# A change to a kernel

A Trainium2 kernel in raw Bass. Each change is traced through the code before it is run; then its result is given, and at the end why.

## The inputs

From the reference program:

~~~python
D_MODEL = 1024
BATCH = 1
SEQ = 512
DEPTH = 1
HEAD_DIM = 64
HEADS_PER_GROUP = 4
DILATED_GROUPS = ((128, 1), (512, 4), (2048, 16))
N_GROUPS = len(DILATED_GROUPS)
N_ATTN_HEADS = N_GROUPS * HEADS_PER_GROUP
ATTN_WIDTH = N_ATTN_HEADS * HEAD_DIM
ATTN_OUT_WIDTH = HEADS_PER_GROUP * HEAD_DIM
ROT_DIM = HEAD_DIM // 4
ROPE_THETA = 500000.0
BLOCK = 128
POOL_WINDOWS = (2, 4, 8, 16)
POOL_GROUP_WIDTH = 128
POOL_WIDTH = len(POOL_WINDOWS) * POOL_GROUP_WIDTH
N_BRANCHES = 2
IN_WIDTH = 3 * ATTN_WIDTH + POOL_WIDTH + N_BRANCHES * D_MODEL
D_FF = 2816
RMS_EPS = 1e-6
DEPTH_2 = 2
N_A_LAYERS = DEPTH_2 // 2
N_B_LAYERS = DEPTH_2 - N_A_LAYERS
RET_HEADS = 4
RET_QK_DIM = 256
RET_V_DIM = 512
RET_WIDTH = RET_HEADS * RET_V_DIM
RET_QK_WIDTH = RET_HEADS * RET_QK_DIM
RET_CHUNK = 128
ROPE_BASE = 10000.0
SB_HEADS = 8
SB_QK_DIM = 128
SB_V_DIM = 256
SB_QK_WIDTH = SB_HEADS * SB_QK_DIM
SB_WIDTH = SB_HEADS * SB_V_DIM
SB_BLOCK = 128
EPS = 1e-6
_drawn_inputs = setup_inputs
def setup_inputs(seed=0):
    out = dict(first_inputs(seed))
    for name, value in second_inputs(seed + 1).items():
        if name != "x":
            out[name + "_2"] = value
    return out
def setup_inputs(seed=0):
    import zlib
    import numpy as np
    out = dict(_drawn_inputs(seed))
    spreads = {}
    factors = {'ffn1_norm': 3.145,
     'mix_norm': 2.907,
     'pool_scale': 3.282,
     'ffn2_norm': 4.103,
     'ret_norm_post_2': 3.319,
     'kv_norm_2': 4.507,
     'sb_norm_pre_2': 4.259,
     'sb_norm_post_2': 4.973}
    for name, (base, spread) in spreads.items():
        noise = np.random.default_rng([zlib.crc32(name.encode()), seed]).standard_normal(out[name].shape)
        drawn = base * np.exp(spread * noise) if base else spread * noise
        out[name] = __import__('jax').numpy.asarray(drawn.astype(out[name].dtype))
    for name, factor in factors.items():
        out[name] = (out[name] * factor).astype(out[name].dtype)
    return out
~~~

## The kernel

This version passes the check below. Parts that the changes do not touch are left out, as marked.

~~~python
from contextlib import ExitStack, contextmanager
import numpy as np
import concourse.bass as bass
from concourse import mybir
F32 = mybir.dt.float32
F32R = mybir.dt.float32r
ALU = mybir.AluOpType
ACT = mybir.ActivationFunctionType
AX_X = mybir.AxisListType.X
P = 128
TOK = 512
D = 1024
DC = D // P
FF = 2816
FC = FF // P
BLK = P * P // P
SLAB = 16 * BLK
PARTS = 4
PART = SLAB // PARTS
RING = 2
BANKS = 4
EPS = 1e-6
NEG = -1e30
N_GROUPS, GROUP_HEADS, HEAD = 3, 4, 64
DIL = 4
UNITS = 2 * DIL
KEYS = TOK + 2 * P
POOL_WINDOWS = (2, 4, 8, 16)
PAD = max(POOL_WINDOWS)
# ... lines 30 to 35 stand in the diff
RET_SKIP = -(TB + RET_VC + 2) % BANKS
RET_BANKS = TB + RET_VC + 2 + RET_SKIP
RET_SEGS = 1 + TB + 2 * 2 + 2 * 2 + DC
GAINS = ["ffn1_norm", "mix_norm", "ffn2_norm", "final_norm", "ret_norm_pre_2", "ret_norm_post_2",
         "kv_norm_2", "sb_norm_pre_2", "sb_norm_post_2"]
class Count:
    def __init__(self):
        self.k, self.turn, self.per = 0, None, 0
    def at(self, extra=0):
        return self.k + extra if self.turn is None else self.turn * self.per + (self.k + extra)
    def landed(self):
        first = 16 * (self.k // RING + 1)
        return first if self.turn is None else self.turn * (16 * self.per // RING) + first
    def next(self, by=1):
        self.k += by
        return self.at()
@contextmanager
def loop(eng, times, *steps):
    with eng.Fori(0, times) as i:
        begin = [c.k for c, _ in steps]
        for c, per in steps:
            c.turn, c.per = i, per
        yield i
        for (c, per), k in zip(steps, begin):
            assert c.k == k + per, (c.k - k, per)
            c.turn, c.k = None, k + per * times
def block_kernel(nc, dram, out):
    with ExitStack() as ctx:
        def sb(name, shape, dt=F32, scope=ctx):
            return scope.enter_context(nc.sbuf_tensor(name, shape, dt))
        def sem(name):
            return ctx.enter_context(nc.semaphore(name))
# ... lines 68 to 74 left out
        tmp = sb("tmp", [P, 6 * TOK])
# ... lines 76 to 90 left out
        signs = tmp[:, 4 * TOK:4 * TOK + 3 * P].rearrange("p (k c) -> p k c", k=3)
        o_unit = tmp[:, 3 * TOK:5 * TOK].rearrange("p (k q) -> p k q", q=P)
        diag = tmp[:, 5 * TOK:5 * TOK + 2 * P].rearrange("p (k q) -> p k q", q=P)
        def t(i, width=TOK):
            return tmp[:, i * TOK:i * TOK + width]
# ... lines 96 to 99 left out
        def by_rows(v):
            return v.rearrange("p k q -> p (k q)")
# ... lines 102 to 148 left out
        with ExitStack() as scope:
            y_sb = sb("y_sb", [P, DC, TOK], F32, scope)
# ... lines 151 to 156 left out
            s_gate = sb("s_gate", [P, SB_VC, TOK], F32, scope)
            so_hi = sb("so_hi", [P, SB_VC, TOK], F32R, scope)
            so_lo = sb("so_lo", [P, SB_VC, TOK], F32R, scope)
            gain_rows = sb("gain_rows", [P, D], F32, scope)
            sq_tok = sb("sq_tok", [P, TB], F32, scope)
            std_tok = sb("std_tok", [P, TB], F32, scope)
            rstd_tok = sb("rstd_tok", [P, TB], F32, scope)
# ... lines 164 to 167 left out
            with ExitStack() as inner:
                h_tok = sb("h_tok", [P, DC, TOK], F32, inner)
# ... lines 170 to 173 left out
        raw_landed = [sem(f"raw_landed{i}") for i in range(RING)]
        const_landed = sem("const_landed")
        x_landed = [sem(f"x_landed{c}") for c in range(DC)]
        mix_landed = sem("mix_landed")
        ret_landed = sem("ret_landed")
        out_landed = sem("out_landed")
        const_ready = sem("const_ready")
        w_hi_ready = sem("w_hi_ready")
        w_ready = sem("w_ready")
        w_part_ready = sem("w_part_ready")
        seg_done = sem("seg_done")
        acc_free = sem("acc_free")
        att_full = sem("att_full")
        att_free = sem("att_free")
        fn_ready = sem("fn_ready")
        prob_ready = sem("prob_ready")
        rden_ready = sem("rden_ready")
        diag_ready = sem("diag_ready")
        turned = sem("turned")
        stage_ready = sem("stage_ready")
        mixed = sem("mixed")
        val_ready = sem("val_ready")
        hi_ready = sem("hi_ready")
        op_ready = sem("op_ready")
        sq_ready = sem("sq_ready")
        ssq_ready = sem("ssq_ready")
        dve_step = sem("dve_step")
        h_ready = sem("h_ready")
        gains_landed = sem("gains_landed")
        y_clear = sem("y_clear")
# ... lines 204 to 210 stand in the diff
        def _(sp):
            n = Count()
            def fetch(src, cols=SLAB):
                sp.wait_ge(w_ready, n.at(1))
                slot = n.k % RING
                sp.dma_start(raw[:, slot, 0:cols], src).then_inc(raw_landed[slot], 16)
                n.next()
            def ffn(name):
                with loop(sp, FC // 2, (n, 2)) as i:
                    for j in range(2):
                        fetch(dram[name + "_up"][2 * i + j])
                with loop(sp, DC, (n, 2)) as i:
                    for j in range(2):
                        fetch(dram[name + "_down"][2 * i + j], FC // 2 * BLK)
            ffn("ffn1")
            for g in range(N_GROUPS):
                fetch(dram["mix_qk"][0, g])
            for i in range(2):
                fetch(dram["mix_pool"][i])
            for j in range(2):
                fetch(dram["mix_v"][j])
            fetch(dram["pool_w"], 4 * BLK)
            for g in range(N_GROUPS):
                fetch(dram["mix_qk"][1, g])
            fetch(dram["mix_v"][2])
            with loop(sp, DC // 4, (n, 6)) as i:
# ... lines 237 to 240 left out
            with loop(sp, DC // 4, (n, 2)) as i:
                for j in range(2):
                    fetch(dram["mix_out"][2 * i + j])
            ffn("ffn2")
            for j in range(2):
                fetch(dram["ret_head"][0, j])
            with loop(sp, RET_HEADS - 1, (n, 8)) as i:
                for j in range(2, 6):
                    fetch(dram["ret_head"][i, j])
                for j in range(2):
                    fetch(dram["ret_head"][i + 1, j])
                for j in range(2):
                    fetch(dram["ret_out"][i, j])
            for j in range(2, 6):
                fetch(dram["ret_head"][RET_HEADS - 1, j])
            for j in range(2):
                fetch(dram["ret_out"][RET_HEADS - 1, j])
            fetch(dram["sb_v"][0])
            fetch(dram["sb_kq"][0])
            fetch(dram["sb_g"][0])
            fetch(dram["sb_kq"][1])
            fetch(dram["sb_v"][1])
            with loop(sp, SB_HEADS // 2 - 1, (n, 8)) as i:
                for j in range(2):
                    fetch(dram["sb_g"][2 * i + (j + 1)])
                    fetch(dram["sb_out"][2 * i + j])
                    fetch(dram["sb_kq"][2 * i + (j + 2)])
                    fetch(dram["sb_v"][2 * i + (j + 2)])
# ... lines 269 to 278 stand in the diff
        def _(pool):
            pool.dma_start(gains[:], dram["gains"]).then_inc(gains_landed, 16)
            for dst, name in ((pool_scale, "pool_scale"), (ident, "ident"), (mean_d, "mean_d"),
                              (mean_v, "mean_v"), (diag_neg, "diag_neg"), (signs, "signs")):
                pool.dma_start(dst if name == "signs" else dst[:], dram[name]).then_inc(const_landed, 16)
            pool.wait_ge(seg_done, FFN_SEGS)
            for dst, name in ((rope_a, "rope_a"), (band, "band"), (classes, "classes"), (rcount, "rcount"), (fold, "fold")):
                pool.dma_start(dst[:], dram[name]).then_inc(mix_landed, 16)
            pool.wait_ge(seg_done, 2 * FFN_SEGS + MIX_SEGS)
            for dst, name in ((rope_b, "rope_b"), (decay, "decay")):
                pool.dma_start(dst[:], dram[name]).then_inc(ret_landed, 16)
# ... lines 290 to 300 stand in the diff
            val, turn, inv = Count(), Count(), Count()
            def prep(cols=SLAB, seg=0):
                slot = n.k % RING
                act.wait_ge(raw_landed[slot], n.landed())
                if s.k:
                    act.wait_ge(seg_done, s.at(seg))
                nc.scalar.activation(w_hi[:, slot, 0:cols], raw[:, slot, 0:cols], ACT.Copy).then_inc(w_hi_ready, 1)
                n.next()
            def prep_part(i):
                slot, cols = n.k % RING, slice(PART * i, PART * (i + 1))
                if i == 0:
                    act.wait_ge(raw_landed[slot], n.landed())
                    act.wait_ge(seg_done, s.at())
                nc.scalar.activation(w_hi[:, slot, cols], raw[:, slot, cols], ACT.Copy).then_inc(
                    w_hi_ready if i == PARTS - 1 else w_part_ready, 1)
                if i == PARTS - 1:
                    n.next()
            def split_val(dst, src):
                act.wait_ge(val_ready, val.next())
                nc.scalar.activation(dst, src, ACT.Copy).then_inc(hi_ready, 1)
            def split_acc(dst, src, seg):
                act.wait_ge(seg_done, s.at(seg))
                nc.scalar.activation(dst, src, ACT.Copy).then_inc(hi_ready, 1)
            def std_of(skip=0, bias=eps, dst=5):
                bank = b.k % BANKS
                act.wait_ge(att_full, b.next(1 + skip))
                nc.scalar.activation(t(dst), att[:, bank, :], ACT.Sqrt, bias=bias[:]).then_inc(fn_ready, 1)
# ... lines 328 to 331 left out
            def weigh(dst, c, gain):
                c = bass.ds(c, 1)
                nc.scalar.activation(dst[:, c, :], h[:, c, :], ACT.Copy, scale=gain[:, c]).then_inc(hi_ready, 1)
            def ffn(next_gain):
# ... lines 336 to 349 left out
                with loop(act, DC // 4, (n, 8), (s, 8), (u, 4), (hr, 4)) as i:
                    for j in range(4):
                        for half in range(2):
# ... lines 353 to 355 left out
                        act.wait_ge(h_ready, hr.next())
# ... lines 357 to 391 left out
            def split_values(dst, o, row, view):
                act.wait_ge(seg_done, s.next())
                for j in range(2):
                    k = 2 * o + j
                    ins = nc.scalar.activation(dst(k), view(acc[:, u.k % BANKS, 256 * j:256 * j + 256]), ACT.Copy, scale=r_tok[:, row + k:row + k + 1])
                ins.then_inc(hi_ready, 1)
                u.next()
            def exps(k):
# ... lines 400 to 402 left out
                nc.scalar.activation(tmp[:, at:at + KEYS], tmp[:, at:at + KEYS], ACT.Exp,
                                     bias=neg_max[:, k:k + 1],
                                     accum_out=den[:, k:k + 1]).then_inc(prob_ready, 1)
            def normalizer(k):
                act.wait_ge(rden_ready, inv.next())
                nc.scalar.activation(diag[:, k % 2, :], ident[:], ACT.Copy, scale=rden[:, k:k + 1]).then_inc(diag_ready, 1)
            def mix_values(j, o):
                heads = slice(GROUP_HEADS * j, GROUP_HEADS * (j + 1))
# ... lines 411 to 437 left out
            for i in range(4):
# ... lines 439 to 444 left out
                split_val(pool_hi[:, i, :], tmp[:, 3 * (PAD + TOK):3 * (PAD + TOK) + TOK])
# ... lines 446 to 495 left out
            def ret_v():
                for k in range(TB):
                    act.wait_ge(seg_done, s.next())
                    nc.scalar.activation(rv_hi[:, k, :], acc[:, u.k % BANKS, :], ACT.Copy, scale=r_tok[:, k:k + 1]).then_inc(hi_ready, 1)
# ... lines 500 to 562 left out
            for c in range(DC):
                act.wait_ge(h_ready, hr.next())
# ... lines 565 to 588 left out
            z, e = tmp[:, 0:TRI_COLS], tmp[:, TRI_COLS:2 * TRI_COLS]
            def sb_soft():
                b.next(TB)
                act.wait_ge(val_ready, val.next())
                nc.scalar.activation(e, e, ACT.Exp).then_inc(act_step, 1)
                act.wait_ge(act_step, step.next())
                nc.scalar.activation(e, e, ACT.Ln, bias=1.0).then_inc(fn_ready, 1)
                split_val(sp_hi[:], e)
            def sb_weights():
                act.wait_ge(att_free, b.next(TB) + BANKS)
                nc.scalar.activation(e, z, ACT.Exp).then_inc(act_step, 1)
                act.wait_ge(act_step, step.next())
                nc.scalar.activation(sp_hi[:], e, ACT.Copy).then_inc(hi_ready, 1)
            def sb_gated():
                for d in range(SB_VC):
                    act.wait_ge(att_free, b.next() + BANKS)
                    nc.scalar.activation(so_hi[:, d, :], s_gate[:, d, :], ACT.Copy).then_inc(hi_ready, 1)
            def take_turned(first, end):
                for j in range(first, end):
                    act.wait_ge(h_turned, j + 1)
                    nc.scalar.activation(h_tok[:, j, :], att[:, b.k % BANKS, :], ACT.Copy).then_inc(h_tok_ready, 1)
                    b.next()
            def sb_body(first, last):
                prep()
                sb_soft()
                s.next(2)
                if not first:
                    prep()
                for o in range(2):
                    act.wait_ge(acc_free, u.next() + BANKS)
                    nc.scalar.activation(s_gate[:, o, :], s_gate[:, o, :], ACT.Silu).then_inc(fn_ready, 1)
                if not first:
                    s.next(DC)
                    u.next(DC)
                sb_weights()
                if last:
                    take_turned(0, TB)
                    nc.scalar.activation(std_tok[:, 0:1], eps[:], ACT.Sqrt, bias=eps[:]).then_inc(act_step, 1)
                    step.next()
                else:
                    sb_kq()
                sb_gated()
                if not last:
                    sb_v()
            step = Count()
            sb_start()
            sb_body(True, False)
            with loop(act, SB_HEADS // 2 - 1, (n, 8), (s, 28), (u, 28), (b, 2 * (2 * TB + SB_VC)),
                      (val, 4), (step, 4)):
# ... lines 638 to 644 stand in the diff
                nc.scalar.activation(tmp[:, at:at + 2 * TOK], by_rows(y_sb[:, 2 * m:2 * m + 2, :]), ACT.Square,
                                     accum_out=sq_tok[:, m:m + 1]).then_inc(act_step, 1)
# ... lines 647 to 654 stand in the diff
            fn, hi, step, sq, prob, mix, op, squared, part = (Count() for _ in range(9))
            tt = nc.vector.tensor_tensor
            stt = nc.vector.scalar_tensor_tensor
            def prep(cols=SLAB):
                slot = n.k % RING
                dve.wait_ge(w_hi_ready, n.at(1))
                tt(w_lo[:, slot, 0:cols], raw[:, slot, 0:cols], w_hi[:, slot, 0:cols].bitcast(F32), ALU.subtract).then_inc(w_ready, 1)
                n.next()
            def prep_part(i):
                slot, cols = n.k % RING, slice(PART * i, PART * (i + 1))
                if i < PARTS - 1:
                    dve.wait_ge(w_part_ready, part.next())
                else:
                    dve.wait_ge(w_hi_ready, n.at(1))
                ins = tt(w_lo[:, slot, cols], raw[:, slot, cols], w_hi[:, slot, cols].bitcast(F32), ALU.subtract)
                if i == PARTS - 1:
                    ins.then_inc(w_ready, 1)
                    n.next()
            def link(ins):
                ins.then_inc(dve_step, 1)
                dve.wait_ge(dve_step, step.next())
            def low(dst, src, hi_part, done=op_ready):
                dve.wait_ge(hi_ready, hi.next())
                tt(dst, src, hi_part.bitcast(F32), ALU.subtract).then_inc(done, 1)
                if done is op_ready:
                    op.next()
            def settle():
                dve.wait_ge(op_ready, op.at())
            def add_square(src, first, weight=None):
                if first:
                    tt(ssq[:], src, src, ALU.mult).then_inc(ssq_ready, 1)
                else:
                    dve.wait_ge(ssq_ready, sq.at())
                    link(tt(t(4), src, src, ALU.mult))
                    if weight is not None:
                        stt(gsq[:], t(4), weight, gsq[:], ALU.mult, ALU.add)
                    tt(ssq[:], ssq[:], t(4), ALU.add).then_inc(ssq_ready, 1)
                sq.next()
            def sum_square(c):
# ... lines 694 to 696 left out
                else:
                    dve.wait_ge(ssq_ready, sq.at())
                    tt(ssq[:], ssq[:], t(c % 4), ALU.add).then_inc(ssq_ready, 1)
# ... lines 700 to 704 left out
            def weigh(dst, c, gain, hi_part):
                c = bass.ds(c, 1)
                dve.wait_ge(hi_ready, hi.next())
                stt(dst[:, c, :], h[:, c, :], gain[:, c], hi_part[:, c, :].bitcast(F32), ALU.mult, ALU.subtract).then_inc(op_ready, 1)
# ... lines 709 to 712 left out
            def split_values(dst, hi_part, o, row, view):
                dve.wait_ge(hi_ready, hi.next())
                for j in range(2):
                    k = 2 * o + j
                    ins = stt(dst(k), view(acc[:, u.k % BANKS, 256 * j:256 * j + 256]), r_tok[:, row + k:row + k + 1], hi_part(k).bitcast(F32), ALU.mult, ALU.subtract)
# ... lines 718 to 720 left out
            def ffn(next_gain, weights=None):
# ... lines 722 to 737 left out
                if weights is not None:
                    link(nc.vector.memset(gsq[:], 0.0))
                nc.vector.memset(ssq[:], 0.0).then_inc(ssq_ready, 1)
                sq.next()
                with loop(dve, DC // 4, (n, 8), (s, 8), (u, 4), (step, 4), (sq, 4), (hr, 4), (hi, 4), (op, 4)) as i:
                    for j in range(4):
# ... lines 744 to 747 left out
                        stt(t(5), acc[:, u.k % BANKS, :], 0.5, rstd[:], ALU.mult, ALU.mult).then_inc(acc_free, 1)
                        dve.wait_ge(acc_free, u.next() + BANKS)
                        tt(h[:, c, :], h[:, c, :], t(5), ALU.add).then_inc(h_ready, 1)
                        dve.wait_ge(h_ready, hr.next())
# ... lines 752 to 769 left out
            def rope_split(o):
                cols = slice(o * TOK, (o + 1) * TOK)
# ... lines 772 to 776 left out
            def rope_done(g, o, split_after):
# ... lines 778 to 781 left out
                tt(t(o), t(o), t(2 + o), ALU.add).then_inc(val_ready, 1)
                low(qk_lo[:, o, g, :], t(o), qk_hi[:, o, g, :])
            def qk(last):
                for g in range(N_GROUPS):
                    for o in range(2):
                        if o == 0:
                            prep()
                            if g == 0 and not last:
                                rstd_of()
                                tt(rope_a[:, 0, :], rope_a[:, 0, :], rstd[:], ALU.mult)
                                link(tt(rope_a[:, 1, :], rope_a[:, 1, :], rstd[:], ALU.mult))
# ... lines 793 to 798 left out
            def scores(k):
                at = KEYS * (k % 2)
                dve.wait_ge(att_full, b.next(2))
                stt(tmp[:, at:at + TOK], att[:, (b.k - 2) % BANKS, :], HEAD ** -0.5, band[:, DIL - 1 - k // 2:DIL - 1 - k // 2 + TOK],
                    ALU.mult, ALU.add)
                stt(tmp[:, at + TOK:at + KEYS], att[:, (b.k - 1) % BANKS, 0:KEYS - TOK], HEAD ** -0.5,
                    classes[:].rearrange("p g c -> p (g c)"), ALU.mult, ALU.add).then_inc(att_free, 2)
                dve.wait_ge(att_free, b.at(BANKS))
                nc.vector.tensor_reduce(neg_max[:, k:k + 1], tmp[:, at:at + KEYS], AX_X, ALU.max,
                                        negate=True).then_inc(val_ready, 1)
            def mix_values(j, o):
                heads = slice(GROUP_HEADS * j, GROUP_HEADS * (j + 1))
# ... lines 811 to 819 left out
            def attend(a):
                def low_probs(k):
                    bank = u.k + 2 * k
                    high, rest = (turned_probs[:, k % 2, :, i, :] for i in range(2))
                    dve.wait_ge(hi_ready, hi.next())
                    tt(rest[:, 0:TB, :], by_blocks(acc[:, bank % BANKS, :]), high[:, 0:TB, :].bitcast(F32), ALU.subtract)
                    dve.wait_ge(hi_ready, hi.next())
                    tt(rest[:, TB:, :], by_blocks(acc[:, (bank + 1) % BANKS, 0:KEYS - TOK]),
                       high[:, TB:, :].bitcast(F32), ALU.subtract).then_inc(stage_ready, 1)
                low_probs(0)
                for k in range(UNITS):
# ... lines 831 to 838 left out
                    nc.vector.tensor_reduce(o_unit[:, k, :], by_part.rearrange("p (s q) -> p q s", s=2), AX_X,
                                            ALU.add).then_inc(acc_free, 2)
# ... lines 841 to 844 left out
            for i, window in enumerate(POOL_WINDOWS):
# ... lines 846 to 850 left out
                rows = [tmp[:, k * width:(k + 1) * width] for k in range(3)]
                settle()
                link(nc.vector.memset(tmp[:, 0:3 * width].rearrange("p (k c) -> p k c", k=3)[:, :, 0:PAD], 0.0))
                dve.wait_ge(seg_done, s.next())
                tt(rows[0][:, PAD:], acc[:, u.k % BANKS, :], rstd[:], ALU.mult).then_inc(acc_free, 1)
                dve.wait_ge(acc_free, u.next() + BANKS)
                src, reach = rows[0], 1
                while reach < window:
                    dst = rows[2] if src is rows[1] else rows[1]
                    link(tt(dst[:, PAD:], src[:, PAD:], src[:, PAD - reach:width - reach], ALU.add))
                    src, reach = dst, 2 * reach
                diff = tmp[:, 3 * width:3 * width + TOK]
                link(stt(diff, src[:, PAD:], 1.0 / window, rows[0][:, PAD:], ALU.mult, ALU.subtract))
                link(tt(diff[:, 0:PAD], src[:, PAD:2 * PAD], rcount[:, i, :], ALU.mult))
                tt(diff[:, 0:PAD], diff[:, 0:PAD], rows[0][:, PAD:2 * PAD], ALU.subtract).then_inc(val_ready, 1)
# ... lines 866 to 906 left out
            with loop(dve, DC // 4, (n, 6), (s, 16), (u, 16), (fn, 8), (hi, 4), (op, 4), (step, 4)) as i:
                for j in range(2):
# ... lines 909 to 915 left out
                    for k in range(2):
# ... lines 917 to 924 left out
                        link(ins)
                        tt(t(2 * k), t(2 * k), t(2 * k + 1), ALU.add).then_inc(val_ready, 1)
# ... lines 927 to 929 left out
            with loop(dve, DC // 4, (n, 2), (s, 4), (u, 4), (step, 4), (sq, 4), (hi, 4), (op, 4)) as i:
                for j in range(2):
                    prep()
                    for o in range(2):
                        c = 4 * i + (2 * j + o)
                        dve.wait_ge(seg_done, s.next())
                        tt(h[:, c, :], acc[:, u.k % BANKS, :], h[:, c, :], ALU.add).then_inc(acc_free, 1)
# ... lines 937 to 943 left out
            link(nc.vector.tensor_scalar(mean_eps[:], mean_d[:], EPS, None, ALU.mult))
# ... lines 945 to 955 left out
            def rope_sums(o, since=0):
                dve.wait_ge(acc_free, u.at(BANKS - since))
                tt(t(0), t(0), t(1), ALU.subtract).then_inc(val_ready, 1)
                tt(t(2), t(2), t(3), ALU.add).then_inc(val_ready, 1)
                for c in range(RET_KC):
                    low(rqk_lo[:, o, c, :], t(2 * c), rqk_hi[:, o, c, :])
            def ret_v():
                for k in range(TB):
                    dve.wait_ge(hi_ready, hi.next())
                    stt(rv_lo[:, k, :], acc[:, u.k % BANKS, :], r_tok[:, k:k + 1], rv_hi[:, k, :].bitcast(F32),
# ... lines 966 to 981 left out
            def outputs(first, end, last):
                for c in range(first, end):
# ... lines 984 to 987 left out
                    tt(y_ret[:, c, :], part, y_ret[:, c, :], ALU.add).then_inc(val_ready, 1)
                    if last and c:
                        sum_square(c - 1)
            def ret_body(head, last):
# ... lines 992 to 998 left out
                for m in range(TB):
                    cols = slice(TRI_AT[m], TRI_AT[m] + TRI[m])
# ... lines 1001 to 1003 left out
                for j in range(DC // RET_HEADS):
                    c = bass.ds(DC // RET_HEADS * head + j, 1)
                    ins = stt(h[:, c, :], h[:, c, :], final[:, c], r_final[:].unsqueeze(1), ALU.mult, ALU.mult)
                link(ins)
# ... lines 1008 to 1013 left out
                link(tt(t(4), r_out[:, 0, :], r_out[:, 1, :], ALU.add))
                link(tt(t(4), t(4), r_out[:, 2, :], ALU.add))
                tt(t(4), t(4), r_out[:, 3, :], ALU.add).then_inc(op_ready, 1)
# ... lines 1017 to 1051 left out
            for o in range(2):
                prep()
                if o == 0:
# ... lines 1055 to 1057 left out
                    link(tt(rope_b[:, 1, :], rope_b[:, 1, :], rstd[:], ALU.mult))
# ... lines 1059 to 1066 left out
            def post_norm(y, gain):
                rstd_of()
                for c in range(DC + 2):
                    if c < DC:
                        stt(t(c % 4), y[:, c, :], gains[:, gain, c:c + 1], rstd[:], ALU.mult, ALU.mult).then_inc(dve_step, 1)
                        step.next()
                    if 1 <= c <= DC:
                        dve.wait_ge(dve_step, step.at(-1 if c < DC else 0))
                        tt(h[:, c - 1, :], h[:, c - 1, :], t((c - 1) % 4), ALU.add).then_inc(h_ready, 1)
                        hr.next()
                    if c >= 2:
                        dve.wait_ge(h_ready, hr.at(-1 if c <= DC else 0))
# ... lines 1079 to 1096 left out
            def sb_start():
# ... lines 1098 to 1103 left out
                link(nc.vector.tensor_scalar(z_scale[:], r_tok[:, 0:TB], float(P) ** -0.5, None, ALU.mult))
                for o in range(2):
                    split_values(lambda k: sv_lo[:, k:k + 1, :], lambda k: sv_hi[:, k:k + 1, :], o, 0, whole_row)
            def sb_out(first, last):
                for c in range(first, last):
                    dve.wait_ge(seg_done, s.next())
                    tt(y_sb[:, c, :], acc[:, u.k % BANKS, :], y_sb[:, c, :], ALU.add).then_inc(acc_free, 1)
                    u.next()
            z, e = tmp[:, 0:TRI_COLS], tmp[:, TRI_COLS:2 * TRI_COLS]
# ... lines 1113 to 1116 left out
            def sb_body(first, last):
                settle()
                for m in range(TB):
                    bank = b.k % BANKS
                    dve.wait_ge(att_full, b.next())
                    stt(z[:, TRI_AT[m]:TRI_AT[m] + TRI[m]], att[:, bank, 0:TRI[m]], z_scale[:, m:m + 1], rstd[:, P * m:],
                        ALU.mult, ALU.mult).then_inc(att_free, 1)
                dve.wait_ge(att_free, b.at(BANKS))
                for m in range(TB):
                    diag = z[:, TRI_AT[m]:TRI_AT[m] + P]
                    ins = tt(diag, diag, diag_neg[:], ALU.add)
                link(ins)
                stt(e, z, -1.0, z, ALU.mult, ALU.min).then_inc(val_ready, 1)
# ... lines 1130 to 1134 left out
                stt(e, z, 0.0, e, ALU.max, ALU.add).then_inc(val_ready, 1)
                if not first:
                    sb_out(0, 2)
# ... lines 1138 to 1141 left out
                if not first:
                    sb_out(2, 4)
                    prep()
                if not first and not last:
                    sb_out(4, DC)
# ... lines 1147 to 1150 left out
                    tt(zm, zm, att[:, (b.k - 1) % BANKS, 0:TRI[m]], ALU.subtract).then_inc(
                        att_free, 1 + TB if last and m == TB - 1 else 1)
                if last:
                    b.next(TB)
                    sb_out(DC // 2, DC - 1)
                low(sp_lo[:], e, sp_hi[:])
                if last:
                    sb_out(DC - 1, DC)
                else:
                    sb_kq()
                for d in range(SB_VC):
                    dve.wait_ge(att_full, b.next())
                    dve.wait_ge(fn_ready, fn.next())
                    tt(s_gate[:, d, :], s_gate[:, d, :], att[:, (b.k - 1) % BANKS, :], ALU.mult).then_inc(att_free, 1)
                    if last:
                        low(so_lo[:, d, :], s_gate[:, d, :], so_hi[:, d, :])
                if not last:
                    for d in range(SB_VC):
                        low(so_lo[:, d, :], s_gate[:, d, :], so_hi[:, d, :])
                if first:
                    link(nc.vector.memset(y_sb[:], 0.0))
                if not last:
                    sb_v()
            sb_start()
            sb_body(True, False)
            with loop(dve, SB_HEADS // 2 - 1, (n, 8), (s, 28), (u, 28), (b, 2 * (2 * TB + SB_VC)),
                      (fn, 2 * (1 + SB_VC)), (hi, 2 * (2 + SB_VC + 4)), (op, 2 * (2 + SB_VC)), (step, 2)):
# ... lines 1178 to 1201 stand in the diff
            op, sq, prob = Count(), Count(), Count()
            staged = Count()
            mm = nc.tensor.matmul
            def slab():
                pe.wait_ge(w_ready, n.at(RING + 1))
                slot = n.k % RING
                n.next()
                return lambda i, width=BLK: (w_hi[:, slot, i * width:(i + 1) * width],
                                             w_lo[:, slot, i * width:(i + 1) * width])
            def bank():
                pe.wait_ge(acc_free, u.at(1))
                u.next()
                return acc[:, (u.k - 1) % BANKS, :]
            def side_bank():
                pe.wait_ge(att_free, b.at(1))
                b.next()
                return att[:, (b.k - 1) % BANKS, :]
            def passes(dst, still, move, first, last):
                mm(dst, still[0], move[0], start=first, stop=False)
                mm(dst, still[0], move[1], start=False, stop=False)
                return mm(dst, still[1], move[0], start=False, stop=last)
            def joint(dst, still, move, first, last):
                mm(dst, still[0], move[0], start=first, stop=False, skip_group_check=True)
                mm(dst, still[0], move[1], start=False, stop=False, skip_group_check=True)
                return mm(dst, still[1], move[0], start=False, stop=last, skip_group_check=True)
            def project(w, first_block, x, chunks=DC, wait=None, dst=None):
                dst = bank() if dst is None else dst
# ... lines 1229 to 1233 left out
            def values(x, blocks, between={}):
                w = slab()
                for k in range(TB):
                    if k % 2 == 0:
                        dst = bank()
# ... lines 1239 to 1251 left out
            def pair(wait=None, between=None):
                w = slab()
                dst = bank(), bank()
# ... lines 1255 to 1263 left out
            def turn_rstd(blocks):
                dst = side_bank()
                for k, tokens in enumerate(blocks):
                    last = mm(dst[:, k:k + 1], rstd[:, tokens], ident[:, 0:1], start=True, stop=True)
                last.then_inc(att_full, 1)
            def ffn(adds, between):
# ... lines 1270 to 1279 left out
                with loop(pe, DC // 4, (n, 8), (u, 4)):
                    for j in range(4):
                        dst = bank()
                        for half in range(2):
                            w = slab()
                            k0 = half * FC // 2
# ... lines 1286 to 1295 left out
            plain = [slice(P * k, P * k + P) for k in range(TB)]
            strided = [slice(r, None, DIL) for r in range(DIL)]
# ... lines 1298 to 1300 left out
            def rotate(o):
                dst = side_bank()
                cols = slice(o * TOK, (o + 1) * TOK)
# ... lines 1304 to 1333 left out
            def scores(k):
                r, rows = k // 2, slice(HEAD * (k % 2), HEAD * (k % 2) + HEAD)
                for g in range(N_GROUPS):
                    if g < 2:
                        dst = side_bank()
                    keys = slice(None) if g == 0 else strided[r]
                    width = TOK if g == 0 else P
                    at = P if g == 2 else 0
                    last = passes(dst[:, at:at + width],
                                  (qk_hi[rows, 0, g, strided[r]], qk_lo[rows, 0, g, strided[r]]),
                                  (qk_hi[rows, 1, g, keys], qk_lo[rows, 1, g, keys]), True, True)
                last.then_inc(att_full, 2)
            def attend(a):
                def turn(k):
                    pe.wait_ge(diag_ready, prob.next())
                    dst = bank(), bank()
                    for i in range(KEYS // P):
                        at = KEYS * (k % 2) + P * i
                        last = mm(dst[i // TB][:, P * (i % TB):P * (i % TB) + P], tmp[:, at:at + P], diag[:, k % 2, :],
# ... lines 1353 to 1387 left out
            def pooled():
                w = slab()
                for i in range(4):
                    pe.wait_ge(op_ready, op.next())
                    passes(bank(), w(i), (pool_hi[:, i, :], pool_lo[:, i, :]), True, True).then_inc(seg_done, 1)
# ... lines 1393 to 1429 left out
            def ret_values(w, dst, half):
                for k in range(TB):
                    if not half:
                        dst.append(bank())
                    for i in range(DC // 2):
                        c = DC // 2 * half + i
                        ins = passes(dst[k], (x_hi[:, c, plain[k]], x_lo[:, c, plain[k]]), w(i, TOK), c == 0, c == DC - 1)
                    if half or k == TB - 1:
                        ins.then_inc(seg_done, 1)
            def ret_body(last):
# ... lines 1440 to 1454 left out
                for c in range(RET_VC):
                    dst = side_bank()
                    for m in range(TB):
                        cols = slice(TRI_AT[m], TRI_AT[m] + TRI[m])
# ... lines 1459 to 1496 left out
            def out_passes(dst, w, j, k):
                m, half = divmod(j, 2)
                return passes(dst, (so_hi[:, k, plain[m]], so_lo[:, k, plain[m]]), w(2 * k + half, TOK),
                              k == 0, k == SB_VC - 1)
            def sb_out(w, first, last):
                for j in range(first, last):
                    dst = bank()
                    for k in range(SB_VC):
                        done = out_passes(dst, w, j, k)
                    done.then_inc(seg_done, 1)
            def turn_h(first, end, taken):
                for j in range(first, end):
                    m, half = divmod(j, 2)
                    if taken:
                        pe.wait_ge(h_tok_ready, j - SB_VC + 1)
                    dst = side_bank()
                    for i in range(TB):
                        done = nc.tensor.transpose(dst[:, P * i:P * i + P], h[:, TB * half + i, plain[m]], ident[:])
                    done.then_inc(h_turned, 1)
            def sb_body(first, last):
# ... lines 1517 to 1521 left out
                if not first:
                    pe.wait_ge(op_ready, op.at())
                    w = slab()
                    sb_out(w, 0, DC // 2 if last else DC)
                pe.wait_ge(op_ready, op.next())
                for m in range(TB):
                    dst = side_bank()
                    for k in range(m, TB):
                        cols = slice(TRI_AT[k], TRI_AT[k] + TRI[k])
# ... lines 1531 to 1534 left out
                if last:
                    sb_out(w, DC // 2, DC)
                    turn_h(0, TB, False)
# ... lines 1538 to 1541 left out
                for d in range(SB_VC):
                    if last:
                        pe.wait_ge(h_tok_ready, d + 1)
                    dst = side_bank()
                    for m in range(TB):
                        cols = slice(TRI_AT[m], TRI_AT[m] + TRI[m])
# ... lines 1548 to 1552 left out
                op.next(SB_VC)
            def sb_start():
                wv = slab()
                keys, query, vals = bank(), bank(), [bank(), bank()]
                dst = side_bank()
                for _ in range(36):
                    mm(dst, ones_r[:], wv(0, TOK)[0], start=True, stop=True)
                w = slab()
                for c in range(DC):
                    pe.wait_ge(op_ready, op.at(c + 1))
                    done = passes(keys, w(c), (kv_hi[:, c, :], kv_lo[:, c, :]), c == 0, c == DC - 1)
                    if c == DC - 1:
                        done.then_inc(seg_done, 1)
                    for k in range(TB):
                        done = joint(vals[k // 2][:, 256 * (k % 2):256 * (k % 2) + 256],
                                     (kv_hi[:, c, plain[k]], kv_lo[:, c, plain[k]]), wv(c, 256),
                                     c == 0 and k % 2 == 0, c == DC - 1)
                        if c == DC - 1 and k % 2:
                            done.then_inc(seg_done, 1)
                op.next(DC)
                for c in range(DC):
                    pe.wait_ge(sq_ready, 2 * DC + c + 1)
                    done = mm(dst, mean_d[:], y_ret[:, c, :], start=c == 0, stop=c == DC - 1)
                done.then_inc(att_full, 1)
                project(w, DC, x, wait=op.k, dst=query)
                op.next(DC)
                pe.wait_ge(att_free, b.at(BANKS))
                turn_rstd(plain)
            sb_start()
            sb_body(True, False)
            with loop(pe, SB_HEADS // 2 - 1, (n, 8), (u, 28), (b, 2 * (2 * TB + SB_VC)), (op, 2 * (2 + SB_VC))):
                for j in range(2):
# ... lines 1585 to 1600 stand in the diff
def columns(w, first, width):
    return w[:, first:first + width].reshape(-1, P, width).transpose(1, 0, 2)
def lay_out(a):
    w = {}
    for f in ("ffn1", "ffn2"):
        up, lin = tiles(a[f + "_w1"][0]), tiles(a[f + "_w3"][0])
        w[f + "_up"] = np.stack([up, lin], 2).reshape(FC, P, SLAB)
        down = tiles(a[f + "_w2"][0]).reshape(DC, P, 2, FC // 2 * BLK)
        w[f + "_down"] = down.transpose(0, 2, 1, 3).reshape(2 * DC, P, FC // 2 * BLK)
    w_in = a["w_in"][0]
    heads = N_GROUPS * GROUP_HEADS * HEAD
    cols = tiles(w_in)
    qc = heads // P
    w["mix_qk"] = np.stack([np.stack([np.stack([cols[2 * g + c], cols[qc + 2 * g + c]], 1)
                                      for g in range(N_GROUPS)]) for c in range(2)]).reshape(2, N_GROUPS, P, SLAB)
    v_cols = columns(w_in, 2 * heads, heads).reshape(P, DC, N_GROUPS, 2, 2 * HEAD)
    w["mix_v"] = np.stack([v_cols[:, :, 0], v_cols[:, :, 1:, 0], v_cols[:, :, 1:, 1]]).reshape(N_GROUPS, P, SLAB)
    pc, gc = 3 * qc, 3 * qc + len(POOL_WINDOWS)
    w["mix_pool"] = cols[pc:gc].reshape(2, 2, P, DC * BLK).transpose(0, 2, 1, 3).reshape(2, P, SLAB)
    w["pool_w"] = a["pool_w"][0].transpose(1, 0, 2).reshape(P, 4 * BLK)
    w["mix_branch"] = np.concatenate([tiles(a["w_branch_attn"][0]), tiles(a["w_branch_pool"][0])], 2)
    w["mix_branch"] = w["mix_branch"].reshape(DC // 2, 2, P, 6 * BLK).transpose(0, 2, 1, 3).reshape(DC // 2, P, 12 * BLK)
    w["mix_gate"] = np.stack([cols[gc:gc + DC], cols[gc + DC:gc + 2 * DC]], 2).reshape(DC, P, SLAB)
    def pairs(c):
        return c.reshape(-1, 2, P, DC * BLK).transpose(0, 2, 1, 3).reshape(-1, P, SLAB)
    w["mix_out"] = pairs(tiles(a["w_out"][0]))
    r = a["ret_w_in_2"][0]
# ... lines 1628 to 1640 left out
    w["sb_kq"] = np.stack([kt[:SB_HEADS], st[:SB_HEADS]], 2).reshape(SB_HEADS, P, SLAB)
    w["sb_v"] = np.stack([columns(kv, SB_HEADS * P + 256 * i, 256) for i in range(SB_HEADS)]).reshape(SB_HEADS, P, SLAB)
    w["sb_g"] = pairs(st[SB_HEADS:])
    w["sb_out"] = a["sb_w_out_2"][0].reshape(SB_HEADS, SB_VC, P, D).transpose(0, 2, 1, 3).reshape(SB_HEADS, P, SLAB)
    w["gain_rows"] = np.broadcast_to(a["sb_norm_post_2"].reshape(1, D), (P, D))
# ... lines 1646 to 1649 left out
def constants():
# ... lines 1651 to 1654 left out
    half = HEAD // 8
    rot = np.zeros((P, P), f)
    for m in range(P):
        d = m % HEAD
        if d < half:
            rot[m + half, m] = -1
        elif d < 2 * half:
            rot[m - half, m] = 1
# ... lines 1663 to 1665 left out
    inv = (f(500000.0) ** (-np.arange(0, 2 * half, 2, dtype=f) / f(2 * half))).astype(f)
    cos, sin = np.ones((P, TOK), f), np.zeros((P, TOK), f)
    for m in range(P):
        if m % HEAD < 2 * half:
            ang = pos * inv[m % HEAD % half]
# ... lines 1671 to 1676 left out
    first = np.arange(1, PAD + 1, dtype=f)
# ... lines 1678 to 1701 left out
~~~

## The check

Each version is built for the chip and then run in the instruction-level simulator with its race detector on. The run must end, and the outputs must be finite and agree with the reference within bounds. A version can fail by a data race, a semaphore race, a deadlock, NaN or inf, wrong values, a read of memory that it has not written, or a refusal by the build. The simulator fills memory that was never written with NaN and refuses most reads of bytes that still belong to an earlier tile.

## Change 1, to the kernel above

~~~diff
--- before.py
+++ after.py
@@ -30,6 +30,7 @@
 RET_HEADS, RET_KC, RET_VC = 4, 2, 4
 SB_HEADS, SB_VC = 8, 2
 TB = TOK // P
+ADDED = 2
 TRI = [TOK - P * m for m in range(TB)]
 TRI_AT = [sum(TRI[:m]) for m in range(TB)]
 TRI_COLS = sum(TRI)
@@ -204,7 +205,8 @@
         h_turned = sem("h_turned")
         h_tok_ready = sem("h_tok_ready")
         gain_landed = sem("gain_landed")
-        y_gained = sem("y_gained")
+        h_stored = sem("h_stored")
+        y_scaled = sem("y_scaled")
         act_step = sem("act_step")
         block = ctx.enter_context(nc.Block())
         @block.sync
@@ -269,10 +271,14 @@
             fetch(dram["sb_g"][SB_HEADS - 1])
             fetch(dram["sb_out"][SB_HEADS - 2])
             fetch(dram["sb_out"][SB_HEADS - 1])
-            for c in range(DC):
-                sp.wait_ge(h_ready, 3 * DC + c + 1)
+            first, rest = slice(0, 2 * ADDED), range(2 * ADDED, DC)
+            sp.wait_ge(h_tok_ready, 2 * ADDED)
+            sp.dma_start(out[:, first, :], h_tok[:, first, :]).then_inc(h_stored, 16)
+            for k, c in enumerate(rest):
+                sp.wait_ge(h_ready, 3 * DC + k + 1)
                 sp.dma_start(out[:, c, :], h_tok[:, c, :]).then_inc(out_landed, 16)
-            sp.wait_ge(out_landed, 16 * DC)
+            sp.wait_ge(h_stored, 16)
+            sp.wait_ge(out_landed, 16 * (ADDED + len(rest)))
         FFN_SEGS = FC * 2 + DC * 2
         MIX_SEGS = 3 * 2 + 3 * 2 + 2 * 2 + 4 + 3 * 2 + DC * 4 + DC
         @block.gpsimd
@@ -290,11 +296,11 @@
             nc.gpsimd.memset(y_ret[:], 0.0).then_inc(y_clear, 1)
             pool.wait_ge(h_ready, 2 * DC + 1)
             pool.dma_start(gain_rows[:], dram["gain_rows"]).then_inc(gain_landed, 16)
-            pool.wait_ge(gain_landed, 16)
-            for m in range(TB - 1):
-                pool.wait_ge(act_step, 2 * SB_HEADS + 1 + m + 1)
+            pool.wait_ge(h_stored, 16)
+            for m in range(ADDED):
                 rows = slice(2 * m, 2 * m + 2)
-                nc.gpsimd.tensor_tensor(by_rows(y_sb[:, rows, :]), by_rows(y_sb[:, rows, :]), gain_rows[:], ALU.mult).then_inc(y_gained, 1)
+                pool.wait_ge(y_scaled, m + 1)
+                pool.dma_start(out[:, rows, :], y_sb[:, rows, :], accum_op=ALU.add).then_inc(out_landed, 16)
         @block.scalar
         def _(act):
             n, s, u, b = Count(), Count(), Count(), Count()
@@ -638,7 +644,7 @@
                 for j in range(2):
                     sb_body(False, False)
             sb_body(False, True)
-            take_turned(TB, TB + SB_VC)
+            take_turned(TB, DC)
             for m in range(TB):
                 act.wait_ge(acc_free, u.next(2) + BANKS)
                 at = 2 * TOK * (m % 2)
@@ -647,8 +653,6 @@
                 act.wait_ge(act_step, step.next())
                 nc.scalar.activation(std_tok[:, m:m + 1], sq_tok[:, m:m + 1], ACT.Sqrt, bias=eps[:],
                                      scale=1.0 / D).then_inc(fn_ready, 1)
-                if m == 0:
-                    take_turned(TB + SB_VC, DC)
         @block.vector
         def _(dve):
             n, s, u, b = Count(), Count(), Count(), Count()
@@ -1178,24 +1182,34 @@
                 for j in range(2):
                     sb_body(False, False)
             sb_body(False, True)
-            def finish(m, y):
+            def take_scale(m):
                 dve.wait_ge(fn_ready, fn.next())
                 link(nc.vector.reciprocal(rstd_tok[:, m:m + 1], std_tok[:, m:m + 1]))
-                dve.wait_ge(h_tok_ready, 2 * m + 2)
-                for half in range(2):
-                    row = h_tok[:, 2 * m + half, :]
-                    stt(row, y[:, TOK * half:TOK * half + TOK], rstd_tok[:, m:m + 1], row, ALU.mult, ALU.add).then_inc(h_ready, 1)
+            def rows_of(v, m):
+                return by_rows(v[:, 2 * m:2 * m + 2, :])
+            def scale(m):
+                take_scale(m)
+                stt(rows_of(y_sb, m), rows_of(y_sb, m), rstd_tok[:, m:m + 1], gain_rows[:], ALU.mult, ALU.mult).then_inc(y_scaled, 1)
+            def weigh_rows(m):
+                dve.wait_ge(acc_free, u.at(BANKS))
+                link(tt(rows_of(h, m), rows_of(y_sb, m), gain_rows[:], ALU.mult))
+            def finish(m):
+                take_scale(m)
+                for j in range(2 * m, 2 * m + 2):
+                    stt(h_tok[:, j, :], h[:, j, :], rstd_tok[:, m:m + 1], h_tok[:, j, :], ALU.mult, ALU.add).then_inc(h_ready, 1)
             settle()
-            last_gained = tmp[:, 4 * TOK:6 * TOK]
-            for m in range(TB):
-                sb_out(2 * m, 2 * m + 2)
-                if m:
-                    dve.wait_ge(y_gained, m)
-                    finish(m - 1, by_rows(y_sb[:, 2 * m - 2:2 * m, :]))
             dve.wait_ge(gain_landed, 16)
-            dve.wait_ge(acc_free, u.at(BANKS))
-            link(tt(last_gained, by_rows(y_sb[:, DC - 2:DC, :]), gain_rows[:], ALU.mult))
-            finish(TB - 1, last_gained)
+            dve.wait_ge(h_turned, DC)
+            sb_out(0, 4)
+            scale(0)
+            sb_out(4, 6)
+            scale(1)
+            weigh_rows(2)
+            sb_out(6, 8)
+            dve.wait_ge(h_tok_ready, DC)
+            finish(2)
+            weigh_rows(3)
+            finish(3)
         @block.tensor
         def _(pe):
             n, u, b = Count(), Count(), Count()
@@ -1585,16 +1599,16 @@
                     sb_body(False, False)
             sb_body(False, True)
             turn_h(TB, TB + SB_VC, True)
+            turn_h(TB + SB_VC, DC, False)
             w = slab()
-            dst = [bank() for _ in range(BANKS)]
+            dst = bank(), bank()
             for k in range(SB_VC):
                 pe.wait_ge(op_ready, op.at(k - SB_VC + 1))
-                for j in range(BANKS):
+                for j in range(2):
                     done = out_passes(dst[j], w, j, k)
                     if k == SB_VC - 1:
                         done.then_inc(seg_done, 1)
-            turn_h(TB + SB_VC, DC, False)
-            sb_out(w, BANKS, DC)
+            sb_out(w, 2, DC)
 def tiles(w):
     k, n = w.shape
     return w.reshape(k // P, P, n // P, P).transpose(2, 1, 0, 3)
~~~

### Trace

1. The diff, in order.
 - `ADDED = 2`, a constant.
 - Semaphore `y_gained` goes; `h_stored` and `y_scaled` come.
 - SP: one DMA of `h_tok` rows 0-3 into `out`, then rows 4-7 one at a time, with new counts on `h_ready`, `h_stored` and `out_landed`.
 - Pool: the three multiplies on `y_sb` go; two accumulating DMAs into `out` come.
 - ACT: `take_turned(TB, DC)` runs at once instead of in two parts.
 - DVE: new tail with `scale`, `weigh_rows` and `finish`; `h` rows 4-7 become scratch; `last_gained` in `tmp` goes.
 - PE: the last two `turn_h` groups move ahead of the output matmuls; the first output batch uses two `acc` banks, not four.

2. PE side banks. Take x as the bank uses before the last body, with four banks and `att_free` ahead by BANKS, as `b.next(...) + BANKS` on ACT implies. Scores use x..x+3, the weights x+4..x+7, turned 0-3 use x+8..x+11, gated x+12 and x+13, turned 4-7 x+14..x+17. Use k needs k+1-4 frees. DVE's `1 + TB if last and m == TB - 1` lifts the frees to x+12, so turned 4 and 5 (x+11, x+12) pass on the count and are guarded by `h_tok_ready, j - SB_VC + 1` = 3 and 4, the evacuation of turned 2 and 3 from those banks.

3. Do turned 6 and 7, with `taken` False, overwrite a bank still read? Use x+16 shares a bank with gated 0 and needs x+13 frees; x+17 shares with gated 1 and needs x+14. Those frees come from `tt(s_gate..., att..., ALU.mult).then_inc(att_free, 1)`, attached to the reading instruction. The banks are free when written. ACT's `b.k % BANKS` for j=4..7 is (x+14)..(x+17) modulo 4, after `h_turned >= 5..8`. The index agrees.

4. Could the new PE order deadlock? PE needs the gated frees before turned 6; DVE gives them inside `sb_body(False, True)`, before `settle()`. DVE then waits `h_turned, DC` = 8 ahead of `sb_out(0, 4)`. PE reaches 8 without any output matmul, since both `turn_h` calls precede `slab()`. ACT gave `h_tok_ready` 4 in `take_turned(0, TB)`, before `sb_gated`. Nothing closes a loop.

5. PE output banks. `dst = bank(), bank()`; for k=0,1 and j=0,1 the two groups lie in separate banks, so no `start` clears the other's bits (the Trainium skill's PSUM page gives a zero region as one bank by quadrants). `op_ready` is awaited at `op.at(-1)` and `op.at(0)`; `sb_out(w, 2, DC)` follows both. Segments finish as j=0..7, one `seg_done` each, matching DVE's eight `s.next()`. Later banks j=4..7 need frees 1..4 of this batch, which `sb_out(0, 4)` gives before any `fn_ready` wait.

6. ACT tail. `take_turned(TB, DC)` needs `h_turned` 5..8, already shown reachable. For m=0..3, `acc_free, u.next(2) + BANKS` is met after DVE's 2, 4, 6 and 8 additions. DVE after four additions waits `fn_ready` for m=0, then after six for m=1, then after eight for m=2 and 3. Each wait comes at or after the additions it needs. No cycle here.

7. Is `y_sb` scaled in place while ACT still squares it? The Square increments `act_step`, ACT waits on that, then Sqrt increments `fn_ready`; `take_scale` waits `fn_ready` before the write. The same chain, through `acc_free`, orders DVE's own additions to rows 2m and 2m+1 before `scale(m)` reads them. `link(reciprocal)` covers `rstd_tok`, which matters because the skill says a same-engine scalar read after a write can be stale.

8. `gain_rows`: Pool no longer waits for it, but no longer reads it. DVE waits `gain_landed, 16` before `scale(0)`. Its [P, 1024] shape matches `rows_of`, two rows of 512.

9. `h` as scratch: does a transpose still read rows 4-7? `turn_h` for half=1 reads `h[:, 4 + i, ...]`, for every token block. The last is j=7, and `dve.wait_ge(h_turned, DC)` orders all eight before `weigh_rows(2)`. `weigh_rows(2)` runs after six additions and waits `u.at(BANKS)`, so rows 4,5 of `y_sb` are complete; `weigh_rows(3)` waits after all eight. Both writes to `h` are linked before `finish` reads them. Closed by that added wait.

10. `finish(2)` and `finish(3)` compute `h[j] * rstd + h_tok[j]` into `h_tok[j]`, j=4..7. `h_tok_ready, DC` shows ACT has written them. `h` holds y times gain, so the value equals residual plus normalised y times gain. For rows 0-3, `scale` makes y times rstd times gain, and `out` receives `h_tok` plus that. The arithmetic agrees, up to rounding.

11. SP. `h_tok_ready >= 4` means rows 0-3 are written, since ACT increments in j order. DVE no longer alters those rows, so the DMA reads stable bytes. Then `h_ready` is awaited at 3*DC + 1..4 = 25..28 for c=4..7; the removed code awaited 25..32 for its eight, and the new tail gives exactly four in j order. Count and row agree.

12. Accumulating DMAs. The skill's DMA page warns that an accumulate beside another access of the same bytes can lose a write, and requires waiting on the earlier DMA. Pool waits `h_stored, 16`, the full count of the sole DMA on that semaphore, before the adds. Rows 0-1 and 2-3 are disjoint; SP's remaining stores touch rows 4-7. `y_scaled` m+1 comes from the writing instruction in order m=0,1. The same page places accumulate on the GpSimd queue only, which is where it is issued; source and destination need no cast if `out` is F32, as the plain store of F32 `h_tok` on SP implies.

13. Is `out_landed` ambiguous, with increments from two queues? Its only printed wait is the total: 2 + 4 DMAs, 16 * 6 = 96. That needs every DMA complete, so no partial mixture satisfies it. `h_stored` has one producer.

14. Rows 6-7 are now written before the output matmuls. They still follow the gated matmuls in PE order and the gated frees on DVE. The output matmuls read `so_hi`, `so_lo` and the weights, and the first two are allocated in the enclosing scope, live beside `h_tok`. No printed line shows an overlap.

15. Weighing: counts, banks and arithmetic close. The riskiest new access is the accumulate into `out` rows 0-3 over SP's store, closed by `pool.wait_ge(h_stored, 16)`; next is scratch in `h`, closed by `dve.wait_ge(h_turned, DC)`. Residual risk lies in the unseen overlap and in operand acceptance of the accumulating DMA. The forecast is a pass.

Verdict before the run: it passes the check (chance of passing: 85 in 100).

### Result

The version failed with a semaphore race.

~~~text
SemaphoreRace: SP (I-455) increments semaphore 113:out_landed from 32 to 48 and is not ordered after Pool (I-10204)'s wait for it >= 32, which can be met by Pool (I-487) (incremented it to 16), Pool (I-489) (incremented it to 32) and also by Pool (I-489) (incremented it to 32) and this update: on hardware the wait may pass after either.
~~~

## Trying a fix

The message names `out_landed`: Pool I-10204 waits for 32. The counts of Pool I-487 and I-489, to 16 and 32, match Pool's `ADDED` accumulating DMAs, 16 each. SP I-455 takes it from 32 to 48; that is one store of rows 4-7. No printed line holds the Pool wait; likely it is an end-of-program wait for Pool's own DMAs. SP's stores follow `h_ready`, not that wait or Pool's additions, so 32 may also be made of one addition and one store. The change set this off by putting `out_landed` on Pool's DMAs beside SP's. A repair must separate the producers: one semaphore per issuing engine. Ordering the stores behind Pool would chain independent rows. SP then waits for both totals, 32 and 64. `h_stored` already has one issuer.

~~~diff
--- before.py
+++ after.py
@@ -208,4 +208,5 @@
         h_stored = sem("h_stored")
         y_scaled = sem("y_scaled")
+        y_gained = sem("y_gained")
         act_step = sem("act_step")
         block = ctx.enter_context(nc.Block())
@@ -279,5 +280,6 @@
                 sp.dma_start(out[:, c, :], h_tok[:, c, :]).then_inc(out_landed, 16)
             sp.wait_ge(h_stored, 16)
-            sp.wait_ge(out_landed, 16 * (ADDED + len(rest)))
+            sp.wait_ge(out_landed, 16 * len(rest))
+            sp.wait_ge(y_gained, 16 * ADDED)
         FFN_SEGS = FC * 2 + DC * 2
         MIX_SEGS = 3 * 2 + 3 * 2 + 2 * 2 + 4 + 3 * 2 + DC * 4 + DC
@@ -301,5 +303,5 @@
                 rows = slice(2 * m, 2 * m + 2)
                 pool.wait_ge(y_scaled, m + 1)
-                pool.dma_start(out[:, rows, :], y_sb[:, rows, :], accum_op=ALU.add).then_inc(out_landed, 16)
+                pool.dma_start(out[:, rows, :], y_sb[:, rows, :], accum_op=ALU.add).then_inc(y_gained, 16)
         @block.scalar
         def _(act):
~~~

With Pool's two additions alone on `y_gained`, a wait for 32 can be met only by both. SP's four stores alone bring `out_landed` to 64, and SP still waits for all six DMAs and for `h_stored`. The cost is one more semaphore; the message's number 113 leaves room below 256. The data path is untouched. What remains is a fault in the new tail that this race hid, such as an unseen overlap of tiles. Chance of passing: 88 in 100.

The patched version passed the check.

The run confirms that with one issuer per semaphore the race is gone and the outputs agree with the reference; the patched version was not run on a chip. It does not show where Pool's wait comes from, which stays a guess. The patch cures the fault for the check, adds no order between stores and additions, and gives up only one more semaphore. No other printed place needs mending.

## Why change 1 failed

The rule that decides the case: a DMA's increment that a wait for other DMAs did not count is safe only if it is ordered after the wait or after the increments that the wait counted. SP's store is ordered after neither. The DMA page of the Trainium skill agrees: DMAs in flight that share a semaphore can fill each other's count. Before the change the printed lines had a single issuer on this semaphore, SP.

On a chip Pool's wait could pass early, but SP's total wait needs all six DMAs and no printed Pool work follows.

On a chip. Only the checker objects to this; by the code and the pages no harm to the result on a chip follows (not run).

The trace in hindsight. Step 13 failed. It asked the right question, "Is `out_landed` ambiguous, with increments from two queues?", and closed it with "Its only printed wait is the total". The arithmetic of 96 is right. What went unchecked was the assumption that a total wait on SP makes a shared semaphore safe for both issuing queues.

The printed code showed the condition, though not the wait itself: Pool's own subtotal can be made up in part by SP's DMAs, so a wait for it on Pool is ambiguous, since SP's stores are ordered neither after such a wait nor after Pool's additions. Step 15 then left this place out of its residual risks.

Step 14 also overstated an order: ACT's writes of `h_tok` rows 6-7 are not ordered before the output matmuls; only PE's transposes precede them in issue. That does not bear on the result.

To carry over. When a change makes a second engine's DMAs increment a completion semaphore, check each queue's own subtotal as well as the printed total wait: a wait for one queue's DMAs, even one not in the printed code, can be met by the other's increments, unless those are ordered after the wait or after the increments that it counts.
